# A change to a kernel

A Trainium2 kernel in Tile for eight cores. Each change is traced through the code before it is run; then its result is given, and at the end why.

## The inputs

From the reference program:

~~~python
D_MODEL = 2048
BATCH = 1
SEQ = 256
DEPTH = 1
HEAD_DIM = 64
A_HEADS = 16
A_KV_HEADS = 4
A_WINDOW = 128
A_BLOCK = 128
B_HEADS = 8
B_BLOCK = 256
B_TOPK = 3
B_QCHUNK = 32
C_HEADS = 8
C_LATENT = 128
IDX_HEADS = 8
IDX_DIM = 32
C_TOPK_MAX = 256
C_QCHUNK = 128
REL_BUCKETS = 32
REL_MAX_DIST = 2048
N_ATTN_HEADS = A_HEADS + B_HEADS + C_HEADS
PEER_HEADS = 8
PEER_KEYS = 128
PEER_N = PEER_KEYS * PEER_KEYS
PEER_QDIM = 256
PEER_TOPK = 16
PEER_TCHUNK = 128
EPS = 1e-6
NEG = -1e30
IN_SPLITS = (A_HEADS * HEAD_DIM, A_KV_HEADS * HEAD_DIM, A_KV_HEADS * HEAD_DIM,
             B_HEADS * HEAD_DIM, B_HEADS * HEAD_DIM, B_HEADS * HEAD_DIM,
             C_HEADS * HEAD_DIM, C_LATENT, IDX_HEADS * IDX_DIM, IDX_DIM, IDX_HEADS,
             D_MODEL, D_MODEL, D_MODEL)
IN_COLS = sum(IN_SPLITS)
kernel_name = "hybrid_gated_swa_moba_dsa_peer"
_drawn_inputs = setup_float32
def setup_float32(seed: int = 0) -> dict:
    key = jax.random.key(0)
    ks = jax.random.split(key, 18)
    def nrm(k, shape, scale):
        return jax.random.normal(k, shape, jnp.float32) * scale
    L = DEPTH
    return {
        "x": nrm(ks[0], (BATCH, SEQ, D_MODEL), 1.0),
        "rel_bias": nrm(ks[1], (REL_BUCKETS, N_ATTN_HEADS), 0.5),
        "g_mix": 1.0 + nrm(ks[2], (L, D_MODEL), 0.02),
        "w_in": nrm(ks[3], (L, D_MODEL, IN_COLS), D_MODEL ** -0.5),
        "a_sinks": nrm(ks[4], (L, A_HEADS), 0.5),
        "c_lat_gain": 1.0 + nrm(ks[5], (L, C_LATENT), 0.02),
        "c_w_uk": nrm(ks[6], (L, C_LATENT, C_HEADS, HEAD_DIM), C_LATENT ** -0.5),
        "c_w_uv": nrm(ks[7], (L, C_LATENT, C_HEADS, HEAD_DIM), C_LATENT ** -0.5),
        "w_br_a": nrm(ks[8], (L, A_HEADS * HEAD_DIM, D_MODEL), (A_HEADS * HEAD_DIM) ** -0.5),
        "w_br_b": nrm(ks[9], (L, B_HEADS * HEAD_DIM, D_MODEL), (B_HEADS * HEAD_DIM) ** -0.5),
        "w_br_c": nrm(ks[10], (L, C_HEADS * HEAD_DIM, D_MODEL), (C_HEADS * HEAD_DIM) ** -0.5),
        "w_out": nrm(ks[11], (L, D_MODEL, D_MODEL), D_MODEL ** -0.5),
        "g_ffn": 1.0 + nrm(ks[12], (L, D_MODEL), 0.02),
        "peer_w_q": nrm(ks[13], (L, D_MODEL, PEER_HEADS * PEER_QDIM), D_MODEL ** -0.5),
        "peer_sub_keys": nrm(ks[14], (L, PEER_HEADS, 2, PEER_KEYS, PEER_QDIM // 2), (PEER_QDIM // 2) ** -0.5),
        "peer_u": nrm(ks[15], (L, PEER_N, D_MODEL), D_MODEL ** -0.5),
        "peer_v": nrm(ks[16], (L, PEER_N, D_MODEL), 0.25),
        "g_final": 1.0 + nrm(ks[17], (D_MODEL,), 0.02),
    }
def setup_float32(seed=0):
    import zlib
    import numpy as np
    out = dict(_drawn_inputs(seed))
    spreads = {}
    factors = {'a_sinks': 23.462, 'c_lat_gain': 5.347, 'g_ffn': 10.319, 'g_final': 7.969}
    for name, (base, spread) in spreads.items():
        noise = np.random.default_rng([zlib.crc32(name.encode()), seed]).standard_normal(out[name].shape)
        drawn = base * np.exp(spread * noise) if base else spread * noise
        out[name] = __import__('jax').numpy.asarray(drawn.astype(out[name].dtype))
    for name, factor in factors.items():
        out[name] = (out[name] * factor).astype(out[name].dtype)
    return out
def setup_inputs():
    return {k: jnp.asarray(v).astype(jnp.bfloat16) for k, v in setup_float32(0).items()}
~~~

## The kernel

This version passes the check below. Parts that the changes do not touch are left out, as marked.

~~~python
import math
import numpy as np
import ml_dtypes
from concourse import bass, mybir
BF = mybir.dt.bfloat16
F32 = mybir.dt.float32
U32 = mybir.dt.uint32
ALU = mybir.AluOpType
AF = mybir.ActivationFunctionType
AX = mybir.AxisListType
ALLC = ("core_a", "core_b", "hbm")
GRP = [list(range(8))]
NEG = -1e30
EPS = 1e-6
def input_shard_spec():
    return {
# ... lines 17 to 19 left out
        "w_br_a": (None, None, ALLC),
        "w_br_b": (None, None, ALLC),
        "w_br_c": (None, None, ALLC),
# ... lines 23 to 35 left out
def _const_tables():
    bf = ml_dtypes.bfloat16
    cb = np.zeros((128, 128 * 3 + 512 + 512), np.float32)
    cb[:, 0:128] = np.eye(128)
    cb[:, 128:256] = np.eye(128)[::-1]
    cb[:, 256:384] = 2.0 * np.eye(128)
    for u in range(512):
        d = 255 - u
        if d >= 0:
            cb[_bucket(d), 384 + u] = 1.0
        else:
            cb[32, 384 + u] = NEG
        if d >= 128:
            cb[33, 384 + u] = NEG
    for r in range(4):
        for p in range(32):
            cb[p, 896 + r * 128 + 32 * r + p] = 1.0
# ... lines 53 to 60 left out
    caus = np.where(np.arange(256)[None, :] <= np.arange(256)[:, None], 0.0, NEG).astype(np.float32)
    sel = np.concatenate([eye, caus], axis=1)
    lanes = np.arange(128, dtype=np.float32)[None, :]
    io = np.repeat(np.arange(128), 32)[None, :].astype(bf)
    return cb.astype(bf), cf, eye, caus, lanes, io
def kernel(tc, ins, outs):
# ... lines 67 to 71 left out
    eye_d = nc.inline_tensor(eye_np, name="tab_eye")
    caus_d = nc.inline_tensor(caus_np, name="tab_caus")
# ... lines 74 to 76 left out
    def exchange(items):
        with tc.collective(replica_groups=GRP, shared_outs=[o for o, *_ in items], sems=1) as cc:
            (recv,) = cc.sems
            n = 0
            for o, i, kind, pat in items:
                n += cc.remote_dma_broadcast_einops(o, i, remote_sem=recv, **{kind: pat})
            cc.wait_inc(recv, n, acquire=[o for o, *_ in items])
    P0 = tc.sbuf_pool(name="p0", bufs=1)
    p0 = P0.__enter__()
    psc = tc.psum_pool(name="ps", bufs=1)
    ps = psc.__enter__()
    def ptr(nm="tr"):
        return ps.tile([128, 1024], BF, name=nm, tag="tr", bufs=2)
    def pmm(nm="mm"):
        return ps.tile([128, 512], F32, name=nm, tag="mm", bufs=3)
    def psm(nm="sm"):
        return ps.tile([128, 512], F32, name=nm, tag="sm", bufs=3)
# ... lines 94 to 100 stand in the diff
    gate = [None]
    def ld(dst, src, depth=4):
        i = nc.sync.dma_start(out=dst, in_=src)
        if len(flight) >= depth:
            tc.add_manual_dep(i.ins, flight[-depth].ins.name, DEP, reason="pace")
        if gate[0] is not None:
            tc.add_manual_dep(i.ins, gate[0].ins.name, DEP, reason="gate")
            gate[0] = None
        flight.append(i)
    def after(i):
        gate[0] = i
    x = p1.tile([128, 2, 2048], BF, name="x", tag="x")
    xv = ins["x"].rearrange("b (a p) d -> p (b a) d", p=128)
    cb = p0.tile([128, 1408], BF, name="cb")
    gv = p0.tile([18, 128], BF, name="gv")
    nc.scalar.dma_start(out=cb[:, 0:128], in_=cb_d[:, 0:128])
    ld(x[:, :, 0:1024], xv[:, :, 0:1024])
    nc.scalar.dma_start(out=gv[0:16, :], in_=ins["g_mix"].rearrange("l (k p) -> (l k) p", p=128))
    ld(x[:, :, 1024:2048], xv[:, :, 1024:2048])
    nc.scalar.dma_start(out=gv[16:18, :], in_=ins["g_ffn"].rearrange("l (k p) -> (l k) p", p=128))
    spid = nc.sync.partition_id()
    identb, antib, twoI = cb[:, 0:128], cb[:, 128:256], cb[:, 256:384]
    oh = cb[0:33, 384:896]
    cf = p0.tile([128, 256], F32, name="cf")
    selsum, hmask, iota16, identf = cf[:, 0:32], cf[:, 32:48], cf[:, 48:64], cf[:, 128:256]
    win = ins["w_in"].rearrange("l (k p) c -> p (l k) c", p=128)
    kcol = spid // 2 * 64
    def wcols(dst, width, col):
        ld(dst, win[:, :, bass.ds(col, width)])
    widx = p1.tile([128, 16, 53], BF, name="widx", tag="widx")
    wcols(widx[:], 53, spid * 53 + 3584)
    relo = p0.tile([33, 4], BF, name="relo")
    nc.vector.memset(relo[32:33, :], 1.0)
    rb = ins["rel_bias"]
    ld(relo[0:32, 0:2], rb[:, bass.ds(spid * 2, 2)])
    ld(relo[0:32, 2:3], rb[:, bass.ds(spid + 16, 1)])
    ld(relo[0:32, 3:4], rb[:, bass.ds(spid + 24, 1)])
    ld(cb[0:33, 384:1408], cb_d[0:33, 384:1408])
    ld(cf[:], cf_d[:, :])
    w3 = p1.tile([128, 16, 128], BF, name="wqbqc", tag="wqbqc")
# ... lines 141 to 152 stand in the diff
    wbrbc = p1.tile([128, 8, 256], BF, name="wbrbc")
    wq = p0.tile([128, 16, 256], BF, name="wq")
    UT = [p0.tile([128, 8, 16, 128], BF, name="UT%d" % b, tag="uv%d" % b) for b in range(2)]
    uns = {}
    def uload(i):
        uns[i] = p0.tile([128, 2048], BF, name="un", tag="un", bufs=3)
        ld(uns[i][:], uv[:, i, :])
    def u_steps(i, engs="VA"):
        for hf in range(2):
            pt = ptr("put")
            for k8 in range(8):
                k = hf * 8 + k8
                nc.tensor.transpose(pt[:, k8 * 128:k8 * 128 + 128], uns[i][:, k * 128:k * 128 + 128], identb)
                if k8 % 2:
                    yield
            dst = UT[i // 8][:, i % 8, hf * 8:hf * 8 + 8, :].rearrange("p a b -> p (a b)")
            if engs[hf] == "V":
                nc.vector.tensor_copy(dst, pt[:])
            else:
                nc.scalar.activation(dst, pt[:], AF.Copy)
    def utrans(i, engs="VA"):
        for _ in u_steps(i, engs):
            pass
    def rsqrt_mean(dst, src, n, w):
        tmp = p0.tile([128, w], F32, name="rstmp")
        nc.vector.tensor_scalar(tmp[:], src, 1.0 / n, EPS, op0=ALU.mult, op1=ALU.add)
        nc.gpsimd.tensor_tensor(dst, tmp[:], epsr[:, 0:w], ALU.pow)
    def row_broadcast(src, nm):
        dg = p0.tile([128, 2, 128], F32, name="dg" + nm)
        for a in range(2):
            nc.vector.tensor_scalar(dg[:, a, :], identf, src[:, a:a + 1], None, op0=ALU.mult)
        pb = psm("pb" + nm)
        nc.tensor.matmul(pb[:, 0:256], lhsT=onesf[:], rhs=dg[:].rearrange("p a c -> p (a c)"), start=True, stop=True)
        rbc = p0.tile([128, 256], F32, name="rbc" + nm)
        nc.scalar.activation(rbc[:], pb[:, 0:256], AF.Copy)
        return rbc
    fillq = []
    def fill(n):
        while n > 0 and fillq:
            if next(fillq[0], 0) == 0:
                fillq.pop(0)
            else:
# ... lines 195 to 209 stand in the diff
    pix = [psm("pix%d" % a) for a in range(2)]
    pj3 = pmm("pj3")
    def xt(q):
        pt = ptr("pxt")
        for k4 in range(4):
            for a in range(2):
                nc.tensor.transpose(pt[:, k4 * 256 + a * 128:k4 * 256 + a * 128 + 128], x[:, a, (4 * q + k4) * 128:(4 * q + k4 + 1) * 128], identb)
        for k4 in range(4):
            k = 4 * q + k4
            src = pt[:, k4 * 256:k4 * 256 + 256]
            nc.scalar.activation(xh[:, k, :], src, AF.Copy, scale=gT[:, k:k + 1])
            nc.vector.scalar_tensor_tensor(xl[:, k, :], src, gT[:, k:k + 1], xh[:, k, :], op0=ALU.mult, op1=ALU.subtract)
    def pixq(q):
        for k in range(4 * q, 4 * q + 4):
            for a in range(2):
                for half, src in enumerate((xh, xl)):
                    nc.tensor.matmul(pix[a][:, 0:53], lhsT=src[:, k, a * 128:(a + 1) * 128], rhs=widx[:, k, :],
                                     start=half == 0 and k == 0, stop=half == 1 and k == 15)
    def pj3q(q):
        for k in range(4 * q, 4 * q + 4):
# ... lines 230 to 288 stand in the diff
    wcols(wg[1][:], 256, spid * 256 + 6056)
    skn = p0.tile([128, 2, 128], BF, name="skn")
    ld(skn[:], ins["peer_sub_keys"].rearrange("l h a k d -> k (l h a) d"))
    iotaI = p0.tile([128, 16], F32, name="iotaI")
# ... lines 293 to 316 stand in the diff
    vsbt = p1.tile([128, 2, 128], BF, name="vsbt")
    def proj_steps(w, width, nm, done):
        p = pmm("pj" + nm)
        for k in range(16):
            nc.tensor.matmul(p[0:width, 0:256], lhsT=w[:, k, 0:width], rhs=xh[:, k, :], start=k == 0, stop=k == 15)
            yield 1
        done(p)
    def v_steps():
        p = pmm("pjv")
        for a in range(2):
            for k in range(16):
                nc.tensor.matmul(p[:, a * 128:a * 128 + 128], lhsT=xh[:, k, a * 128:(a + 1) * 128], rhs=w5[:, k, :], start=k == 0, stop=k == 15)
                if k % 2:
# ... lines 330 to 352 stand in the diff
        nc.tensor.transpose(pk[0:32, a * 128:a * 128 + 128], idxv[:, a, 384:416], identf)
    nc.vector.tensor_copy(ikT[:], pk[0:32, 0:256])
    iqT = p1.tile([32, 8, 32], F32, name="iqT")
    pq = psm("piq")
    for h in range(8):
        for a in range(2):
            nc.tensor.matmul(pq[0:32, h * 32:h * 32 + 32], lhsT=idxv[:, a, 128 + 32 * h:160 + 32 * h], rhs=sel[:, a, :], start=a == 0, stop=a == 1)
    nc.scalar.activation(iqT[:].rearrange("p h q -> p (h q)"), pq[0:32, 0:256], AF.Copy)
    pw = psm("piw")
    for a in range(2):
        nc.tensor.matmul(pw[:, 0:8], lhsT=sel4[:, a, :, :].rearrange("p h q -> p (h q)"), rhs=idxv[:, a, 416:424], start=a == 0, stop=a == 1)
    iwp = p1.tile([128, 2], F32, name="iwp")
    iwj = p1.tile([128, 2, 8], F32, name="iwj")
    for g in range(2):
        nc.vector.tensor_tensor_reduce(out=iwj[:, g, :], in0=pw[:, 0:8], in1=hmask[:, g * 8:g * 8 + 8], scale=1.0, scalar=0.0,
                                       op0=ALU.mult, op1=ALU.add, accum_out=iwp[:, g:g + 1])
    rl = p1.tile([128, 2, 256], F32, name="rl", tag="rl")
    pl = []
    for g in range(2):
# ... lines 372 to 404 stand in the diff
    rz = p1.tile([128, 8], F32, name="rz")
    ske = p1.tile([128, 4], F32, name="ske")
    def scores(hd, qt):
        s = psm("ps%d%d" % (hd, qt))
        n = 128 * (qt + 1)
        sv = s[:, 0:n]
        qs = slice(qt * 128, qt * 128 + 128)
        nc.tensor.matmul(sv, lhsT=antib, rhs=toep[:, hd, 256 - n:256], start=True, stop=False)
        if hd < 2:
            o = hd * 64
            nc.tensor.matmul(sv, lhsT=qa[o:o + 64, qs], rhs=ka[o:o + 64, 0:n], start=False, stop=True)
        elif hd == 2:
            nc.tensor.matmul(sv, lhsT=qb[:, qs], rhs=kb[:, 0:n], start=False, stop=True)
# ... lines 418 to 459 stand in the diff
        if hd < 3:
            vs = slice(64, 128) if hd == 2 else slice(0, 64)
            v0, v1 = vsbt[:, 0, vs], vsbt[:, 1, vs]
            o = 64 if hd == 1 else 0
            dst = py[o:o + 64, 0:256]
            nc.tensor.matmul(dst, lhsT=v0, rhs=pT[:, 0:256], start=True, stop=False)
            nc.tensor.matmul(dst[:, 128:256], lhsT=v1, rhs=pT[:, 256:384], start=False, stop=True)
# ... lines 467 to 530 stand in the diff
    ld(wout[:, 8:16, :], ins["w_out"].rearrange("l (k p) c -> p (l k) c", p=128)[:, 8:16, :])
    for i in range(2):
        uload(i)
    mg = p1.tile([128, 2, 256], BF, name="mg")
    mt = [p1.tile([128, 512], F32, name="mt%d" % ty, tag=("idx", "wqbqc", "wvv")[ty]) for ty in range(3)]
    def branch(ty):
        o = (slice(0, 128), slice(0, 64), slice(64, 128))[ty]
        w, yy = (wbra, yA) if ty == 0 else (wbrbc, yBC)
        p = pmm("pbr%d" % ty)
        for dt in range(2):
            for k in range(8):
                nc.tensor.matmul(p[:, dt * 256:dt * 256 + 256], lhsT=w[o, k, dt * 128:dt * 128 + 128], rhs=yy[o, k, :], start=k == 0, stop=k == 7)
        nc.vector.scalar_tensor_tensor(mt[ty][:], th[ty][:].rearrange("p a t -> p (a t)"), 1.0, p[:], op0=ALU.add, op1=ALU.mult)
    branch(0)
    branch(1)
# ... lines 546 to 554 stand in the diff
    ld(wq[:, 8:16, :], ins["peer_w_q"].rearrange("l (k p) c -> p (l k) c", p=128)[:, 8:16, :])
    uload(2)
    for i in range(2):
        utrans(i, "VA")
    zl = p0.tile([128, 2, 256], BF, name="zl")
    sq = p1.tile([128, 2, 256], F32, name="sq", tag="wqa")
    x2T = p0.tile([128, 2, 256], F32, name="x2T")
    px2 = [pmm("px2%d" % dt) for dt in range(2)]
    for dt in range(2):
        dst = px2[dt][:, 0:256]
        for a in range(2):
            nc.tensor.matmul(dst[:, a * 128:a * 128 + 128], lhsT=xo[:, a, dt * 128:dt * 128 + 128], rhs=twoI, start=a == 0, stop=False)
    for dt in range(2):
        dst = px2[dt][:, 0:256]
        for k in range(16):
            nc.tensor.matmul(dst, lhsT=wout[:, k, dt * 128:dt * 128 + 128], rhs=mga[:, k // 2, k % 2, :], start=False, stop=k == 15)
        nc.vector.tensor_scalar(zl[:, dt, :], dst, zsc[:, dt:dt + 1], None, op0=ALU.mult)
        nc.scalar.activation(sq[:, dt, :], dst, AF.Square, scale=0.5)
        nc.scalar.activation(x2T[:, dt, :], dst, AF.Copy, scale=0.5)
    pss = psm("pss")
# ... lines 575 to 577 left out
    ssl = p0.tile([128, 2], F32, name="ssl")
    zi = nc.vector.tensor_copy(ssl[:], pss[:, 0:2])
    P1.__exit__(None, None, None)
    P2 = tc.sbuf_pool(name="p2", bufs=1, reuse_waits="tile")
    p2 = P2.__enter__()
    za = p2.tile([128, 8, 2, 256], BF, name="za", tag="za")
    ssa = p0.tile([128, 8, 2], F32, name="ssa")
    exchange([(za[:], zl[:], "repeat", "R p a f -> S p R a f"),
              (ssa[:], ssl[:], "repeat", "R p f -> S p R f")])
    after(zi)
# ... lines 588 to 591 left out
    ss2 = p0.tile([128, 2], F32, name="ss2")
    nc.vector.reduce_sum(ss2[:], ssa[:].rearrange("p r a -> p a r"), axis=AX.X)
    r2 = p0.tile([128, 2], F32, name="r2")
    rsqrt_mean(r2[:], ss2[:], 2048, 2)
    MAN1.__exit__(None, None, None)
    SPM = tc.manual_schedule(engines={ET.SP, ET.PE})
    SPM.__enter__()
    pkt = ptr("pkt")
    for hf in range(2):
        nc.tensor.transpose(pkt[:, hf * 128:hf * 128 + 128], skn[:, hf, :], identb)
# ... lines 602 to 604 left out
    for hf in range(2):
        p = pmm("pwq")
        for k in range(16):
            nc.tensor.matmul(p[:, 0:256], lhsT=wq[:, k, hf * 128:hf * 128 + 128], rhs=zk(k), start=k == 0, stop=k == 15)
        nc.scalar.activation(qh[:, 0, hf, :], p[:, 0:256], AF.Copy)
        nc.vector.tensor_tensor(qh[:, 1, hf, :], p[:, 0:256], qh[:, 0, hf, :], ALU.subtract)
    rbc2 = row_broadcast(r2, "2")
    utrans(3)
    S = p2.tile([128, 2, 2, 128], F32, name="S", tag="S")
    slots = p2.tile([128, 2, 3, 16], BF, name="slots")
    for a in range(2):
        p = psm("psk")
        for hf in range(2):
            for hl in range(2):
                nc.tensor.matmul(p[:, hf * 128:hf * 128 + 128], lhsT=qh[:, hl, hf, a * 128:a * 128 + 128], rhs=kT[:, hf, :], start=hl == 0, stop=hl == 1)
        nc.scalar.activation(S[:, a, :, :].rearrange("p h k -> p (h k)"), p[:, 0:256], AF.Copy, scale=r2[:, a:a + 1])
    for a in range(2):
        v16 = p2.tile([128, 2, 16], F32, name="v16", tag="v16", bufs=2)
        i16 = p2.tile([128, 2, 16], U32, name="i16", tag="i16", bufs=2)
        if16 = p2.tile([128, 2, 16], F32, name="if16", tag="if16", bufs=2)
        for hf in range(2):
            wk = p2.tile([128, 128], F32, name="wk", tag="wk", bufs=2)
            nc.vector.max(v16[:, hf, 0:8], S[:, a, hf, :])
            nc.vector.max_index(i16[:, hf, 0:8], v16[:, hf, 0:8], S[:, a, hf, :])
            nc.vector.match_replace(wk[:], v16[:, hf, 0:8], S[:, a, hf, :], -3e38)
            nc.vector.max(v16[:, hf, 8:16], wk[:])
            nc.vector.max_index(i16[:, hf, 8:16], v16[:, hf, 8:16], wk[:])
        nc.vector.tensor_copy(if16[:], i16[:])
        cand = p2.tile([128, 16, 16], F32, name="cand", tag="cand", bufs=2)
        nc.vector.tensor_tensor(cand[:], v16[:, 0, :].unsqueeze(2).to_broadcast([128, 16, 16]), v16[:, 1, :].unsqueeze(1).to_broadcast([128, 16, 16]), ALU.add)
        cw = p2.tile([128, 256], F32, name="cw", tag="cw", bufs=2)
        cfl = cand[:].rearrange("p a b -> p (a b)")
        t16 = p2.tile([128, 16], F32, name="t16", tag="t16", bufs=2)
        pos = p2.tile([128, 16], U32, name="pos", tag="pos", bufs=2)
        nc.vector.max(t16[:, 0:8], cfl)
        nc.vector.max_index(pos[:, 0:8], t16[:, 0:8], cfl)
        nc.vector.match_replace(cw[:], t16[:, 0:8], cfl, -3e38)
        nc.vector.max(t16[:, 8:16], cw[:])
        nc.vector.max_index(pos[:, 8:16], t16[:, 8:16], cw[:])
        nm = p2.tile([128, 1], F32, name="nm", tag="nm", bufs=2)
        nc.vector.tensor_scalar(nm[:], t16[:, 0:1], -1.0, None, op0=ALU.mult)
        ge = p2.tile([128, 16], F32, name="ge", tag="ge", bufs=2)
        gz = p2.tile([128, 1], F32, name="gz", tag="gz", bufs=2)
        nc.scalar.activation(ge[:], t16[:], AF.Exp, bias=nm[:], accum_out=gz[:])
        nc.vector.reciprocal(gz[:], gz[:])
        nc.vector.tensor_scalar(slots[:, a, 2, :], ge[:], gz[:], None, op0=ALU.mult)
        pab = p2.tile([128, 2, 16], U32, name="pab", tag="pab", bufs=2)
        nc.vector.tensor_scalar(pab[:, 0, :], pos[:], 4, None, op0=ALU.logical_shift_right)
        nc.vector.tensor_scalar(pab[:, 1, :], pos[:], 15, None, op0=ALU.bitwise_and)
        pabf = p2.tile([128, 2, 16], F32, name="pabf", tag="pabf", bufs=2)
        nc.vector.tensor_copy(pabf[:], pab[:])
        for hf in range(2):
            eq = p2.tile([128, 16, 16], F32, name="eq", tag="eq", bufs=2)
            nc.vector.tensor_tensor(eq[:], pabf[:, hf, :].unsqueeze(2).to_broadcast([128, 16, 16]), iota16.unsqueeze(1).to_broadcast([128, 16, 16]), ALU.is_equal)
            nc.vector.tensor_tensor(eq[:], eq[:], if16[:, hf, :].unsqueeze(1).to_broadcast([128, 16, 16]), ALU.mult)
            with nc.allow_low_precision("small integers are exact in bf16"):
                nc.vector.reduce_sum(slots[:, a, hf, :], eq[:], axis=AX.X)
    io = p2.tile([128, 128, 32], BF, name="io", tag="io")
    ld(io[:].rearrange("p a b -> p (a b)"), io_d[0:1, :].to_broadcast([128, 4096]))
# ... lines 664 to 667 left out
    def a_steps(i):
        p = pmm("pA")
        for k in range(16):
            nc.tensor.matmul(p[:, 0:256], lhsT=UT[i // 8][:, i % 8, k, :], rhs=zk(k), start=k == 0, stop=k == 15)
            yield
        ag = p2.tile([128, 256], F32, name="ag", tag="ag", bufs=3)
        nc.vector.tensor_tensor(ag[:], p[:, 0:256], rbc2[:], ALU.mult)
        nc.scalar.activation(HA[:, i, :], ag[:], AF.Gelu_apprx_tanh)
    def g_steps():
        for c in range(8):
            oj = p2.tile([128, 128, 32], BF, name="oj", tag="oj", bufs=2)
# ... lines 679 to 685 left out
        for _ in range(n):
# ... lines 687 to 714 left out
    for i in range(GS, 16):
# ... lines 716 to 720 left out
        st = a_steps(i)
# ... lines 722 to 776 left out
~~~

## The check

Each version is built for the chip and then run in the instruction-level simulator with its race detector on. The run must end, and the outputs must be finite and agree with the reference within bounds. A version can fail by a data race, a semaphore race, a deadlock, NaN or inf, wrong values, a read of memory that it has not written, or a refusal by the build. The simulator fills memory that was never written with NaN and refuses most reads of bytes that still belong to an earlier tile. Tile gives a tile its slot at its first write; tiles of one tag take their slots in the order in which the code first writes them, while other ready work may be reordered; a deadlock over slots is found when the kernel is built. The race detector takes semaphore waits and drains, with what follows from them, as order. Queue order serves between TensorE's matmuls and transposes, except in the row-tile case below; on another engine it does not order a compute instruction's write after an earlier compute instruction's read, whatever the distance. It also counts as data races, when nothing orders them, two engines on one PSUM bank and 32-partition quadrant, reads included; two matmuls from different row tiles of one tiling mode into one bank and quadrant; and two Pool instructions in which different Q7 cores both read or both write the same 16 partitions, the cores being counted from each operand's start partition. A wait on an engine's compute instruction covers its earlier compute instructions. Most reads of SBUF or PSUM bytes last written under another tensor's name are refused, padding included.

## Change 1, to the kernel above

~~~diff
--- before.py
+++ after.py
@@ -94,7 +94,7 @@
     P1 = tc.sbuf_pool(name="p1", bufs=1)
     p1 = P1.__enter__()
     ET = mybir.EngineType
-    MAN1 = tc.manual_schedule(engines={ET.PE, ET.DVE, ET.Activation, ET.SP, ET.Pool})
+    MAN1 = tc.manual_schedule(engines={ET.PE, ET.DVE, ET.Activation, ET.SP})
     MAN1.__enter__()
     DEP = mybir.DependencyInfo(mybir.DependencyClass.Sync, mybir.DependencyReason.DATA)
     flight = []
@@ -141,12 +141,22 @@
     wcols(w3[:, :, 0:64], 64, spid * 64 + 1536)
     wcols(w3[:, :, 64:128], 64, spid * 64 + 3072)
     ld(cb[:, 128:384], cb_d[:, 128:384])
+    w1 = p1.tile([128, 16, 128], BF, name="wqa", tag="wqa")
+    wcols(w1[:], 128, spid * 128)
+    w2 = p1.tile([128, 16, 128], BF, name="wka", tag="wka")
+    wcols(w2[:, :, 0:64], 64, kcol + 1024)
+    sel = p0.tile([128, 2, 32], F32, name="sel")
+    ld(sel[:], eye_d[:, :].rearrange("(a p) c -> p a c", p=128)[:, :, bass.ds(spid * 32, 32)])
+    cmask = p0.tile([32, 256], F32, name="cmask")
+    ld(cmask[:], caus_d[bass.ds(spid * 32, 32), :])
     uv = ins["peer_u"].rearrange("l (i j) d -> j (l i) d", j=128)
     vv = ins["peer_v"].rearrange("l (i j) d -> j (l i) d", j=128)
     epsr = p0.tile([128, 2], F32, name="nhalf")
     nc.vector.memset(epsr[:], -0.5)
     onesf = p0.tile([128, 128], F32, name="onesf")
     nc.vector.memset(onesf[:], 1.0)
+    zero = p1.tile([128, 512], BF, name="zero", tag="th2")
+    nc.vector.memset(zero[:], 0.0)
     wg = [p1.tile([128, 16, 256], BF, name="wg%d" % ty, tag="wg", bufs=2) for ty in range(2)]
     xo = p1.tile([128, 2, 256], BF, name="xo")
     wbra = p1.tile([128, 8, 256], BF, name="wbra")
@@ -195,15 +205,21 @@
                 n -= 1
     def fill_all():
         fill(10 ** 9)
-    junk = p1.tile([128, 4, 1024], BF, name="junk", tag="wout")
-    junk2 = p1.tile([128, 2048], F32, name="junk2", tag="wg", bufs=2)
-    ssx = p0.tile([128, 4], F32, name="ssx")
-    nc.gpsimd.tensor_tensor(junk2[:, 0:1024], x[:, 1, 0:1024], x[:, 1, 0:1024], ALU.mult)
-    nc.scalar.activation(junk[:, 0, :], x[:, 0, 0:1024], AF.Square, accum_out=ssx[:, 0:1])
+    warm = psm("warm")
+    for _ in range(11):
+        nc.tensor.matmul(warm[:], lhsT=zero[:, 0:128], rhs=zero[:], start=True, stop=True)
+    junk = p1.tile([128, 2, 2, 1024], BF, name="junk", tag="wout")
+    ssx = p0.tile([128, 2, 2], F32, name="ssx")
+    def stats(hf):
+        x0, x1 = x[:, 0, hf * 1024:hf * 1024 + 1024], x[:, 1, hf * 1024:hf * 1024 + 1024]
+        nc.scalar.activation(junk[:, 0, hf, :], x0, AF.Square, accum_out=ssx[:, 0, hf:hf + 1])
+        nc.vector.scalar_tensor_tensor(junk[:, 1, hf, :], x1, 1.0, x1, op0=ALU.mult, op1=ALU.mult, accum_out=ssx[:, 1, hf:hf + 1])
+    stats(0)
     pg = ptr("pgv")
     nc.tensor.transpose(pg[:, 0:18], gv[:], identb[0:18, 0:18])
     gT = p0.tile([128, 18], F32, name="gT")
     nc.vector.tensor_copy(gT[:], pg[:, 0:18])
+    stats(1)
     zsc = p0.tile([128, 2], F32, name="zsc")
     xh = p1.tile([128, 16, 256], BF, name="xh")
     xl = p1.tile([128, 16, 256], BF, name="xl", tag="xl")
@@ -230,59 +246,48 @@
             nc.tensor.matmul(pj3[:, 0:256], lhsT=w3[:, k, :], rhs=xh[:, k, :], start=k == 0, stop=k == 15)
     xt(0)
     xt(1)
-    pixq(0)
-    xt(2)
     pv = psm("pval")
     nc.tensor.matmul(pv[0:4, 0:512], lhsT=relo[0:33, :], rhs=oh, start=True, stop=True)
-    pixq(1)
-    nc.gpsimd.tensor_tensor(junk2[:, 1024:2048], x[:, 1, 1024:2048], x[:, 1, 1024:2048], ALU.mult)
+    xt(2)
+    ss1 = p0.tile([128, 2], F32, name="ss1")
+    nc.vector.tensor_tensor(ss1[:], ssx[:, :, 0], ssx[:, :, 1], ALU.add)
+    r = p0.tile([128, 2], F32, name="r")
+    rsqrt_mean(r[:], ss1[:], 2048, 2)
+    pixq(0)
+    pj3q(0)
     xt(3)
     vsb = p1.tile([4, 512], BF, name="vsb")
+    pixq(1)
+    pj3q(1)
+    pixq(2)
+    pj3q(2)
+    pixq(3)
+    ixs = p1.tile([128, 2, 53], F32, name="ixs")
+    for a in range(2):
+        li = nc.vector.tensor_scalar(ixs[:, a, :], pix[a][:, 0:53], r[:, a:a + 1], None, op0=ALU.mult)
+    idx = p1.tile([128, 2, 8, 53], F32, name="idx", tag="idx")
     nc.vector.tensor_copy(vsb[:], pv[0:4, 0:512])
     nc.vector.memset(vsb[0:2, 0:128], NEG)
-    nc.scalar.activation(junk[:, 1, :], x[:, 0, 1024:2048], AF.Square, accum_out=ssx[:, 1:2])
-    nc.vector.reduce_sum(ssx[:, 2:3], junk2[:], axis=AX.X)
-    pixq(2)
-    pj3q(0)
-    pj3q(1)
-    pixq(3)
-    ss1 = p0.tile([128, 2], F32, name="ss1")
-    nc.vector.tensor_tensor(ss1[:, 0:1], ssx[:, 0:1], ssx[:, 1:2], ALU.add)
-    nc.vector.tensor_copy(ss1[:, 1:2], ssx[:, 2:3])
-    r = p0.tile([128, 2], F32, name="r")
-    rsqrt_mean(r[:], ss1[:], 2048, 2)
-    ixs = p1.tile([128, 2, 53], F32, name="ixs")
-    for a in range(2):
-        li = nc.vector.tensor_scalar(ixs[:, a, :], pix[a][:, 0:53], r[:, a:a + 1], None, op0=ALU.mult)
-    idx = p1.tile([128, 2, 8, 53], F32, name="idx", tag="idx")
     exchange([(idx[:], ixs[:], "repeat", "R p a f -> S p a R f")])
     idxv = idx[:].rearrange("p a r f -> p a (r f)")
     va = val_d[:, :]
     toep = p1.tile([128, 4, 256], BF, name="toep", tag="widx")
     ld(val_d[:, :], vsb[:])
-    w1 = p1.tile([128, 16, 128], BF, name="wqa", tag="wqa")
-    wcols(w1[:], 128, spid * 128)
-    sel = p0.tile([128, 2, 32], F32, name="sel")
-    ld(sel[:], eye_d[:, :].rearrange("(a p) c -> p a c", p=128)[:, :, bass.ds(spid * 32, 32)])
-    w2 = p1.tile([128, 16, 128], BF, name="wka", tag="wka")
-    wcols(w2[:, :, 0:64], 64, kcol + 1024)
-    cmask = p0.tile([32, 256], F32, name="cmask")
-    ld(cmask[:], caus_d[bass.ds(spid * 32, 32), :])
+    after(li)
+    w4 = p1.tile([128, 16, 64], BF, name="wkb", tag="wkb")
+    wcols(w4[:], 64, spid * 64 + 2048)
+    w5 = p1.tile([128, 16, 128], BF, name="wvv", tag="wvv")
+    wcols(w5[:, :, 0:64], 64, kcol + 1280)
     ld(toep[:], bass.AP(tensor=va.tensor, offset=va.offset, ap=[[1, 128], [512, 4], [1, 256]]))
+    wcols(w5[:, :, 64:128], 64, spid * 64 + 2560)
     cgain = p0.tile([128, 128], BF, name="cgain")
     ld(cgain[:], ins["c_lat_gain"][:, :].to_broadcast([128, 128]))
     wuk2 = p0.tile([128, 2, 64], BF, name="wuk2")
     ukv = ins["c_w_uk"].rearrange("l c h d -> c (l h) d")
     ld(wuk2[:, 0:1, :], ukv)
     ld(wuk2[:, 1:2, :], ukv)
-    after(li)
-    w4 = p1.tile([128, 16, 64], BF, name="wkb", tag="wkb")
-    wcols(w4[:], 64, spid * 64 + 2048)
     snk = p0.tile([128, 2], BF, name="snk")
     ld(snk[:], ins["a_sinks"][:, :].to_broadcast([128, 2]))
-    w5 = p1.tile([128, 16, 128], BF, name="wvv", tag="wvv")
-    wcols(w5[:, :, 0:64], 64, kcol + 1280)
-    wcols(w5[:, :, 64:128], 64, spid * 64 + 2560)
     wuv = p0.tile([128, 1, 64], BF, name="wuv")
     ld(wuv[:], ins["c_w_uv"].rearrange("l c h d -> c (l h) d"))
     wcols(wg[0][:], 256, spid * 256 + 4008)
@@ -293,24 +298,27 @@
     ld(iotaI[:], lanes_d[0:1, bass.ds(spid * 16, 16)].to_broadcast([128, 16]))
     gfin = p0.tile([128, 256], BF, name="gfin")
     ld(gfin[:], ins["g_final"][:].unsqueeze(0).to_broadcast([128, 256]))
-    pj3q(2)
     pj3q(3)
     rbc = row_broadcast(r, "1")
     nc.vector.tensor_scalar(zsc[:], gT[:, 16:18], 0.5, None, op0=ALU.mult)
     sel4 = p1.tile([128, 2, 4, 32], F32, name="sel4")
     nc.vector.tensor_copy(sel4[:], sel[:].unsqueeze(2).to_broadcast([128, 2, 4, 32]))
-    for k in range(16):
-        nc.tensor.matmul(pj3[64:128, 256:512], lhsT=w3[:, k, 64:128], rhs=xl[:, k, :], start=k == 0, stop=k == 15)
+    def scaled(dst, src, sc, n0, n1, nm):
+        t = p1.tile([128, 256], F32, name="st" + nm, tag="gt", bufs=3)
+        nc.scalar.activation(t[n0:n1, :], src, AF.Copy, scale=sc)
+        nc.gpsimd.tensor_tensor(dst, t[n0:n1, :], rbc[n0:n1, :], ALU.mult)
     qb = p1.tile([64, 256], BF, name="qb")
-    nc.vector.scalar_tensor_tensor(qb[:], pj3[0:64, 0:256], 0.125, rbc[0:64, :], op0=ALU.mult, op1=ALU.mult)
     qcf = p1.tile([128, 256], F32, name="qcf")
     qch = p1.tile([128, 2, 256], BF, name="qch")
-    qcl = p1.tile([128, 256], F32, name="qcl", tag="gt", bufs=2)
-    nc.vector.scalar_tensor_tensor(qcf[64:128, :], pj3[64:128, 0:256], 0.125, rbc[64:128, :], op0=ALU.mult, op1=ALU.mult)
-    nc.vector.scalar_tensor_tensor(qcl[64:128, :], pj3[64:128, 256:512], 0.125, rbc[64:128, :], op0=ALU.mult, op1=ALU.mult)
-    nc.vector.tensor_tensor(qcf[64:128, :], qcf[64:128, :], qcl[64:128, :], ALU.add)
-    nc.vector.tensor_copy(qch[64:128, 0, :], qcf[64:128, :])
-    nc.vector.tensor_tensor(qch[64:128, 1, :], qcf[64:128, :], qch[64:128, 0, :], ALU.subtract)
+    def pj3_steps():
+        for k in range(16):
+            nc.tensor.matmul(pj3[64:128, 256:512], lhsT=w3[:, k, 64:128], rhs=xl[:, k, :], start=k == 0, stop=k == 15)
+            yield 1
+        nc.scalar.activation(qcf[64:128, :], pj3[64:128, 256:512], AF.Copy)
+        nc.vector.tensor_tensor(qcf[64:128, :], pj3[64:128, 0:256], qcf[64:128, :], ALU.add)
+        nc.vector.scalar_tensor_tensor(qcf[64:128, :], qcf[64:128, :], 0.125, rbc[64:128, :], op0=ALU.mult, op1=ALU.mult)
+        nc.gpsimd.tensor_copy(qch[64:128, 0, :], qcf[64:128, :])
+        nc.gpsimd.tensor_tensor(qch[64:128, 1, :], qcf[64:128, :], qch[64:128, 0, :], ALU.subtract)
     qa = p1.tile([128, 256], BF, name="qa")
     ka = p1.tile([128, 256], BF, name="ka")
     kb = p1.tile([64, 256], BF, name="kb")
@@ -330,23 +338,34 @@
                     yield 1
             nc.scalar.activation(vsbt[:, a, :], p[:, a * 128:a * 128 + 128], AF.Copy, scale=r[:, a:a + 1])
     th = [p1.tile([128, 2, 256], F32, name="th%d" % ty, tag=("wkb", "rl", "th2")[ty]) for ty in range(3)]
+    late = []
+    def flush_tanh():
+        while late:
+            ty, dt, gt = late.pop(0)
+            nc.scalar.activation(th[ty][:, dt, :], gt[:], AF.Tanh)
     def gate_steps(ty):
         for dt in range(2):
             p = pmm("pgt")
             for k in range(16):
                 nc.tensor.matmul(p[:, 0:256], lhsT=wg[ty][:, k, dt * 128:dt * 128 + 128], rhs=xh[:, k, :], start=k == 0, stop=k == 15)
                 yield 1
-            gt = p1.tile([128, 256], F32, name="gt", tag="gt", bufs=2)
-            nc.vector.tensor_tensor(gt[:], p[:, 0:256], rbc[:], ALU.mult)
-            nc.scalar.activation(th[ty][:, dt, :], gt[:], AF.Tanh, scale=0.5)
+            gt = p1.tile([128, 256], F32, name="gt", tag="gt", bufs=3)
+            nc.scalar.activation(gt[:], p[:, 0:256], AF.Copy, scale=0.5)
+            nc.gpsimd.tensor_tensor(gt[:], gt[:], rbc[:], ALU.mult)
+            if late:
+                flush_tanh()
+            late.append((ty, dt, gt))
     nc.gpsimd.tensor_copy(w2[:, :, 64:128], w2[:, :, 0:64])
-    fillq.append(proj_steps(w1, 128, "1", lambda p: nc.vector.scalar_tensor_tensor(qa[:], p[:, 0:256], 0.125, rbc[:], op0=ALU.mult, op1=ALU.mult)))
-    fillq.append(proj_steps(w2, 128, "2", lambda p: nc.vector.tensor_tensor(ka[:], p[:, 0:256], rbc[:], ALU.mult)))
-    fillq.append(proj_steps(w4, 64, "4", lambda p: nc.vector.tensor_tensor(kb[:], p[0:64, 0:256], rbc[0:64, :], ALU.mult)))
+    for _ in proj_steps(w1, 128, "1", lambda p: scaled(qa[:], p[:, 0:256], 0.125, 0, 128, "1")):
+        pass
+    scaled(qb[:], pj3[0:64, 0:256], 0.125, 0, 64, "3")
+    fillq.append(proj_steps(w2, 128, "2", lambda p: scaled(ka[:], p[:, 0:256], 1.0, 0, 128, "2")))
+    fillq.append(proj_steps(w4, 64, "4", lambda p: scaled(kb[:], p[0:64, 0:256], 1.0, 0, 64, "4")))
     fillq.append(v_steps())
+    fillq.append(pj3_steps())
     fillq.append(gate_steps(0))
     fillq.append(gate_steps(1))
-    fill(16)
+    fill(12)
     ikT = p1.tile([32, 256], F32, name="ikT")
     pk = psm("pik")
     for a in range(2):
@@ -372,33 +391,13 @@
         pl.append(psm("plg"))
         nc.tensor.matmul(pl[g][:, 0:256], lhsT=iqT[:, 4 * g:4 * g + 4, :].rearrange("p h q -> p (h q)"), rhs=ikT[:], start=True, stop=True)
         nc.vector.tensor_scalar(rl[:, g, :], pl[g][:, 0:256], 0.0, iwp[:, g:g + 1], op0=ALU.max, op1=ALU.mult)
-    ssc = p1.tile([128, 2], F32, name="ssc")
-    cj = p1.tile([128, 128], F32, name="cj")
-    fill(4)
+    fill(6)
     psc2 = psm("psc")
     for g in range(2):
         nc.tensor.matmul(psc2[0:32, 0:256], lhsT=selsum, rhs=rl[:, g, :], start=g == 0, stop=g == 1)
     sc = p1.tile([32, 256], F32, name="sc")
     nc.vector.tensor_tensor(sc[:], psc2[0:32, 0:256], cmask[:], ALU.add)
     m8 = p1.tile([32, 8], F32, name="m8")
-    for rnd in range(8):
-        nc.vector.max(m8[:], sc[:])
-        nc.vector.match_replace(sc[:], m8[:], sc[:], -3e38)
-        fill(6)
-    mk = p1.tile([32, 256], BF, name="mk")
-    mi = nc.vector.tensor_scalar(mk[:], sc[:], -2e38, NEG, op0=ALU.is_gt, op1=ALU.mult)
-    mka = p1.tile([32, 8, 256], BF, name="mka", tag="wqa")
-    exchange([(mka[:], mk[:], "repeat", "R p f -> S p R f")])
-    after(mi)
-    ld(wbra[:], ins["w_br_a"].rearrange("l (k p) c -> p (l k) c", p=128))
-    ld(wbrbc[0:64, :, :], ins["w_br_b"].rearrange("l (k p) c -> p (l k) c", p=64))
-    ld(wbrbc[64:128, :, :], ins["w_br_c"].rearrange("l (k p) c -> p (l k) c", p=64))
-    ld(xo[:], xv[:, :, bass.ds(spid * 256, 256)])
-    for a in range(2):
-        nc.vector.tensor_tensor_reduce(out=cj[:], in0=idxv[:, a, 0:128], in1=idxv[:, a, 0:128], scale=1.0, scalar=0.0,
-                                       op0=ALU.mult, op1=ALU.add, accum_out=ssc[:, a:a + 1])
-    rc = p1.tile([128, 2], F32, name="rc")
-    rsqrt_mean(rc[:], ssc[:], 128, 2)
     mx = p1.tile([128, 8], F32, name="mx")
     ngm = p1.tile([128, 8], F32, name="ngm")
     zz = p1.tile([128, 8], F32, name="zz")
@@ -418,42 +417,46 @@
         else:
             for x1, x2_ in ((0, 0), (0, 1), (1, 0)):
                 nc.tensor.matmul(sv, lhsT=qab[:, x1, qs], rhs=cnT[:, x2_, 0:n], start=False, stop=False)
-            for rr in range(4):
-                nc.tensor.matmul(sv, lhsT=cb[0:32, 896 + rr * 128:1024 + rr * 128], rhs=mka[:, qt * 4 + rr, 0:n], start=False, stop=rr == 3)
         return sv
-    def softmax(hd, qt, sv):
-        n = 128 * (qt + 1)
+    def smax(hd, qt):
         c = hd * 2 + qt
-        nc.vector.reduce_max(mx[:, c:c + 1], sv, axis=AX.X)
+        nc.vector.reduce_max(mx[:, c:c + 1], sv[hd, qt], axis=AX.X)
         if hd < 2:
             nc.vector.tensor_scalar(ngm[:, c:c + 1], mx[:, c:c + 1], snk[:, hd:hd + 1], -1.0, op0=ALU.max, op1=ALU.mult)
         else:
             nc.vector.tensor_scalar(ngm[:, c:c + 1], mx[:, c:c + 1], -1.0, None, op0=ALU.mult)
-        pr = p1.tile([128, 256], BF, name="pr%d%d" % (hd, qt), tag="pr", bufs=4)
-        nc.scalar.activation(pr[:, 0:n], sv, AF.Exp, bias=ngm[:, c:c + 1], accum_out=zz[:, c:c + 1])
-        if hd < 2:
-            nc.scalar.activation(ske[:, c:c + 1], snk[:, hd:hd + 1], AF.Exp, bias=ngm[:, c:c + 1])
-        return pr
-    def normalize(hd, prs):
+    def sexp(hd):
+        for qt in range(2):
+            n = 128 * (qt + 1)
+            c = hd * 2 + qt
+            pr[hd, qt] = p1.tile([128, 256], BF, name="pr%d%d" % (hd, qt), tag="pr", bufs=4)
+            nc.scalar.activation(pr[hd, qt][:, 0:n], sv[hd, qt], AF.Exp, bias=ngm[:, c:c + 1], accum_out=zz[:, c:c + 1])
+            if hd < 2:
+                nc.scalar.activation(ske[:, c:c + 1], snk[:, hd:hd + 1], AF.Exp, bias=ngm[:, c:c + 1])
+    def norm(hd, eng=None):
         c = hd * 2
         if hd < 2:
             nc.vector.tensor_tensor(zz[:, c:c + 2], zz[:, c:c + 2], ske[:, c:c + 2], ALU.add)
         nc.vector.reciprocal(rz[:, c:c + 2], zz[:, c:c + 2])
         for qt in range(2):
             n = 128 * (qt + 1)
-            nc.vector.tensor_scalar(prs[qt][:, 0:n], prs[qt][:, 0:n], rz[:, c + qt:c + qt + 1], None, op0=ALU.mult)
+            (eng or nc.gpsimd).tensor_scalar(pr[hd, qt][:, 0:n], pr[hd, qt][:, 0:n], rz[:, c + qt:c + qt + 1], None, op0=ALU.mult)
     ya_l = p1.tile([128, 256], BF, name="ya_l")
     yb_l = p1.tile([64, 256], BF, name="yb_l")
     yc_l = p1.tile([128, 256], BF, name="yc_l")
     yA = p1.tile([128, 8, 256], BF, name="yA", tag="x")
     yBC = p1.tile([128, 8, 256], BF, name="yBC", tag="wka")
-    def ptrans(hd, prs):
+    def ptrans(hd, fast=False):
+        prs = (pr[hd, 0], pr[hd, 1])
         pp = ptr("ppt%d" % hd)
         nc.tensor.transpose(pp[:, 0:128], prs[0][:, 0:128], identb)
         nc.tensor.transpose(pp[:, 128:256], prs[1][:, 0:128], identb)
         nc.tensor.transpose(pp[:, 256:384], prs[1][:, 128:256], identb)
         pT = p1.tile([128, 384], BF, name="pT%d" % hd, tag="pT", bufs=2)
-        nc.vector.tensor_copy(pT[:], pp[:, 0:384])
+        if fast:
+            nc.vector.tensor_copy(pT[:], pp[:, 0:384])
+        else:
+            nc.scalar.activation(pT[:], pp[:, 0:384], AF.Copy)
         return pT
     def values(hd, pT):
         py = psm("py%d" % hd)
@@ -467,64 +470,125 @@
             return nc.scalar.activation(yb_l[:] if hd == 2 else ya_l[o:o + 64, :], dst, AF.Copy)
         nc.tensor.matmul(py[:, 0:256], lhsT=cnh[:, 0, 0, :], rhs=pT[:, 0:256], start=True, stop=False)
         nc.tensor.matmul(py[:, 128:256], lhsT=cnh[:, 0, 1, :], rhs=pT[:, 256:384], start=False, stop=True)
-        oc = p1.tile([128, 256], BF, name="oc")
+        oc = p1.tile([128, 256], BF, name="oc", tag="pr", bufs=4)
         nc.scalar.activation(oc[:], py[:, 0:256], AF.Copy)
         py2 = psm("py2")
         nc.tensor.matmul(py2[64:128, 0:256], lhsT=wuv[:, 0, :], rhs=oc[:], start=True, stop=True)
         return nc.scalar.activation(yc_l[64:128, :], py2[64:128, 0:256], AF.Copy)
-    sA = [scores(0, 0), scores(0, 1)]
-    pA0 = [softmax(0, q, sA[q]) for q in range(2)]
+    ssc = p1.tile([128, 2], F32, name="ssc")
+    cj = p1.tile([128, 128], F32, name="cj")
+    rc = p1.tile([128, 2], F32, name="rc")
     cn = p1.tile([128, 2, 128], F32, name="cn")
     cnh = p1.tile([128, 2, 2, 128], BF, name="cnh")
+    cnT = p1.tile([128, 2, 256], BF, name="cnT")
+    wukT = p1.tile([128, 128], BF, name="wukT")
+    qab = p1.tile([128, 2, 256], BF, name="qab")
+    def top(n):
+        for _ in range(n):
+            nc.vector.max(m8[:], sc[:])
+            yield 1
+            nc.vector.match_replace(sc[:], m8[:], sc[:], -3e38)
+            yield 1
+    tg = top(8)
+    def t64(n=1):
+        for _ in range(n):
+            next(tg, 0)
+    pr = {}
+    sv = {}
+    def mxop(hd, qt):
+        nc.vector.reduce_max(mx[:, hd * 2 + qt:hd * 2 + qt + 1], sv[hd, qt], axis=AX.X)
+    t64(2)
+    fill(20)
+    for a in range(2):
+        nc.vector.tensor_tensor_reduce(out=cj[:], in0=idxv[:, a, 0:128], in1=idxv[:, a, 0:128], scale=1.0, scalar=0.0,
+                                       op0=ALU.mult, op1=ALU.add, accum_out=ssc[:, a:a + 1])
+        t64()
+    rsqrt_mean(rc[:], ssc[:], 128, 2)
+    t64()
+    for qt in range(2):
+        sv[0, qt] = scores(0, qt)
+    fill(6)
     for a in range(2):
         nc.vector.scalar_tensor_tensor(cn[:, a, :], idxv[:, a, 0:128], rc[:, a:a + 1], cgain[:], op0=ALU.mult, op1=ALU.mult)
-        nc.scalar.activation(cnh[:, 0, a, :], cn[:, a, :], AF.Copy)
+        nc.gpsimd.tensor_copy(cnh[:, 0, a, :], cn[:, a, :])
         nc.gpsimd.tensor_tensor(cnh[:, 1, a, :], cn[:, a, :], cnh[:, 0, a, :], ALU.subtract)
-    fill(6)
-    sB = [scores(1, 0), scores(1, 1)]
-    normalize(0, pA0)
-    pA1 = [softmax(1, q, sB[q]) for q in range(2)]
-    tA0 = ptrans(0, pA0)
+        t64()
+    for qt in range(2):
+        smax(0, qt)
+        t64()
+    fill(8)
+    sv[1, 0] = scores(1, 0)
+    sexp(0)
+    t64()
+    smax(1, 0)
+    t64()
+    fill(8)
+    sv[1, 1] = scores(1, 1)
     pct = ptr("pct")
     for a in range(2):
         for hl in range(2):
             nc.tensor.transpose(pct[:, hl * 256 + a * 128:hl * 256 + a * 128 + 128], cnh[:, hl, a, :], identb)
     nc.tensor.transpose(pct[:, 512:640], wuk2[:].rearrange("p a d -> p (a d)"), identb)
-    cnT = p1.tile([128, 2, 256], BF, name="cnT")
+    norm(0)
+    t64()
+    smax(1, 1)
+    t64()
+    fill(8)
     nc.scalar.activation(cnT[:].rearrange("p a t -> p (a t)"), pct[:, 0:512], AF.Copy)
-    wukT = p1.tile([128, 128], BF, name="wukT")
-    nc.vector.tensor_copy(wukT[:], pct[:, 512:640])
+    nc.scalar.activation(wukT[:], pct[:, 512:640], AF.Copy)
+    sexp(1)
+    t64()
+    tA0 = ptrans(0)
+    fill(6)
+    sv[2, 0] = scores(2, 0)
+    t64()
+    norm(1)
+    sv[2, 1] = scores(2, 1)
+    smax(2, 0)
     values(0, tA0)
+    t64(20)
+    mk = p1.tile([32, 256], BF, name="mk")
+    mi = nc.vector.tensor_scalar(mk[:], sc[:], -2e38, NEG, op0=ALU.is_gt, op1=ALU.mult)
+    mka = p1.tile([32, 8, 256], BF, name="mka", tag="wout")
+    exchange([(mka[:], mk[:], "repeat", "R p f -> S p R f")])
+    after(mi)
+    ld(wbra[:], ins["w_br_a"].rearrange("l (k p) c -> p (l k) c", p=128))
+    ld(wbrbc[0:64, :, :], ins["w_br_b"].rearrange("l (k p) c -> p (l k) c", p=64))
+    wg.append(p1.tile([128, 16, 256], BF, name="wg2", tag="wg", bufs=2))
+    wcols(wg[2][:], 256, spid * 256 + (4008 + 2048 * 2))
+    ld(wbrbc[64:128, :, :], ins["w_br_c"].rearrange("l (k p) c -> p (l k) c", p=64))
+    ld(xo[:], xv[:, :, bass.ds(spid * 256, 256)])
+    smax(2, 1)
+    sexp(2)
+    fill(4)
     pqa = psm("pqab")
     for hl in range(2):
         nc.tensor.matmul(pqa[:, 0:256], lhsT=wukT[64:128, :], rhs=qch[64:128, hl, :], start=hl == 0, stop=hl == 1)
-    qab = p1.tile([128, 2, 256], BF, name="qab")
     nc.scalar.activation(qab[:, 0, :], pqa[:, 0:256], AF.Copy)
     nc.vector.tensor_tensor(qab[:, 1, :], pqa[:, 0:256], qab[:, 0, :], ALU.subtract)
-    normalize(1, pA1)
-    tA1 = ptrans(1, pA1)
+    tA1 = ptrans(1)
     fill(4)
-    sB = [scores(2, 0), scores(2, 1)]
-    pB = [softmax(2, q, sB[q]) for q in range(2)]
+    norm(2)
     values(1, tA1)
-    sC = [scores(3, 0)]
-    pC = [softmax(3, 0, sC[0])]
-    sC.append(scores(3, 1))
-    normalize(2, pB)
-    pC.append(softmax(3, 1, sC[1]))
-    tB = ptrans(2, pB)
-    fill(4)
+    for qt in range(2):
+        sv[3, qt] = scores(3, qt)
+    tB = ptrans(2)
+    fill(6)
     values(2, tB)
     exchange([(yA[:], ya_l[:], "repeat", "R p f -> S p R f"),
               (yBC[0:64, :, :], yb_l[:], "repeat", "R p f -> S p R f")])
-    normalize(3, pC)
-    tC = ptrans(3, pC)
-    fill(4)
+    for qt in range(2):
+        for rr in range(4):
+            nc.tensor.matmul(sv[3, qt], lhsT=cb[0:32, 896 + rr * 128:1024 + rr * 128], rhs=mka[:, qt * 4 + rr, 0:128 * (qt + 1)], start=False, stop=rr == 3)
+        smax(3, qt)
+    sexp(3)
+    norm(3, nc.vector)
+    fill(12)
+    tC = ptrans(3, True)
+    fill(6)
     ci = values(3, tC)
     exchange([(yBC[64:128, :, :], yc_l[64:128, :], "repeat", "R p f -> S p R f")])
     fill_all()
-    wg.append(p1.tile([128, 16, 256], BF, name="wg2", tag="wg", bufs=2))
-    wcols(wg[2][:], 256, spid * 256 + (4008 + 2048 * 2))
     wout = p1.tile([128, 16, 256], BF, name="wout", tag="wout")
     after(ci)
     ld(wout[:, 0:8, :], ins["w_out"].rearrange("l (k p) c -> p (l k) c", p=128)[:, 0:8, :])
@@ -546,9 +610,15 @@
     nc.vector.tensor_tensor(mt[0][:], mt[0][:], mt[1][:], ALU.add)
     fillq.append(gate_steps(2))
     fill_all()
+    flush_tanh()
     mga = p1.tile([128, 8, 2, 256], BF, name="mga", tag="xl")
-    branch(2)
-    mgi = nc.vector.tensor_tensor(mg[:].rearrange("p a t -> p (a t)"), mt[0][:], mt[2][:], ALU.add)
+    p = pmm("pbr2")
+    for dt in range(2):
+        d = slice(dt * 256, dt * 256 + 256)
+        for k in range(8):
+            nc.tensor.matmul(p[:, d], lhsT=wbrbc[64:128, k, dt * 128:dt * 128 + 128], rhs=yBC[64:128, k, :], start=k == 0, stop=k == 7)
+        nc.vector.scalar_tensor_tensor(mt[2][:, d], th[2][:, dt, :], 1.0, p[:, d], op0=ALU.add, op1=ALU.mult)
+        mgi = nc.vector.tensor_tensor(mg[:, dt, :], mt[0][:, d], mt[2][:, d], ALU.add)
     exchange([(mga[:], mg[:], "repeat", "R p a f -> S p R a f")])
     after(mgi)
     ld(wq[:, 0:8, :], ins["peer_w_q"].rearrange("l (k p) c -> p (l k) c", p=128)[:, 0:8, :])
~~~

### Trace

1. Hunks in order.
 - MAN1 drops Pool from the manual engines.
 - Loads of `w1`, `w2[:, :, 0:64]`, `sel` and `cmask` move up. New `zero` (bf16 [128,512], tag "th2").
 - 11 warm-up matmuls into `psm("warm")`. `junk2` goes. `junk` is [128,2,2,1024] and `ssx` is [128,2,2]; statistics run on ACT and DVE.
 - `pv`, `pixq`, `pj3q`, the `r` computation and the loads are reordered.
 - `scaled` is added (tag "gt", bufs 3: ACT, then Pool). The low half of `pj3` becomes `pj3_steps`.
 - `gate_steps` defers its Tanh through `late` and `flush_tanh`. Fill queue and fill counts change.
 - Top-k becomes the generator `top`, stepped by `t64`. `mka` moves to tag "wout", `oc` to tag "pr". Softmax is split into `smax`, `sexp` and `norm`. Mask matmuls come after `values(2)`. `wg[2]` loads early.
 - `flush_tanh()` is added after the `gate_steps(2)` fill. `branch(2)` is written out by halves.

2. PSUM tag "sm", 3 slots. First writes run `warm`, `pv`, `pix0`, `pix1`. `pix1` needs `warm`'s slot, which is free after its 11 matmuls. `pb1` needs one more: `vsb`'s copy of `pv` stands before `row_broadcast` in DVE order and needs no later instruction. Closed.

3. `zero` is written by `nc.vector.memset(zero[:], 0.0)` over all 512 columns before the warm-up reads it. Its tag passes to `th[2]`, first written after the `gate_steps(2)` matmuls, long after the warm-up. Closed.

4. Statistics: `stats(0)` writes `ssx[:, 0, 0:1]` and `ssx[:, 1, 0:1]`; `stats(1)` writes column 1 of each. `ss1 = ssx[:, :, 0] + ssx[:, :, 1]` therefore has all four inputs, and equals sums over 2048 columns for each a. `junk` is 2*2*1024*2 = 8192 bytes, as before. Closed.

5. `pj3`: the ACT read of `pj3[0:64, 0:256]` for `qb` follows `pj3q(3)`. The later group on `pj3[64:128, 256:512]` begins with `start=True`, which by the Trainium skill's PSUM page clears bits and not data over the bank and the written quadrants; the group in columns 0:256 has ended. `qcf[64:128]` is ACT-written before DVE adds to it, with one PSUM input. Pool's operands (`t`, `rbc`, `qcf`, `qch`) are all SBUF. Closed.

6. Fill counts. After the direct `proj_steps(w1)`, the queue holds w2 16, w4 16, v 2*8=16, pj3 16, gate0 32, gate1 32: boundaries at 16, 32, 48, 64, 96, 128. Running totals are 12, 18, 38, 44, 52, 60, 68, 74, then 78, 82, 88, 100, 106, then `fill_all`.
 - `scores(0, qt)` stands at 38: `ka`, finished past 16, exists.
 - `scores(2, 0)` stands at 74: `kb` is finished past 32.
 - `values(0, tA0)` at 74: both halves of `vsbt`, past 48, exist.
 - `pqa` at 78 reads `qch`, finished past 64. Closed.

7. Does the early `wg[2]` load deadlock? It takes `wg[0]`'s slot ("wg", 2 slots), written at count 74, while gate0 ends past 96, inside `fill(12)`. SP waits there for PE. Before that fill PE needs the `mka` exchange, which stands before the `wg[2]` load, and `xh`, `qa` and the like. The loads behind `wg[2]` (`wbrbc[64:128]`, `xo`) are used only after `fill_all`. No cycle appears in the printed lines.

8. Top-k: `top(8)` has 16 yields. Calls before the 20: 2, 2, 1, 2, 2, 1, 1, 1, 1, 1, 1 = 15. `t64(20)` runs the rest, so the eighth `match_replace` precedes `mk`. `m8` and `sc` stay in DVE program order with Tile's dependencies. Closed.

9. "sm" later: `sv[0,0]`, `sv[0,1]` and `sv[1,0]` are live together; `sexp(0)` frees two before `sv[1,1]`. `sv[2,0]` and `sv[2,1]` come after `sexp(1)`, with `py0` third. `sv[3,0]` and `sv[3,1]` stay open while `py2` takes the third slot; each slot is one bank, so no other group's start clears their bits before the mask matmuls. Closed.

10. "pr", 4 slots: `pr[2,*]` reuse `pr[0,*]`, read by `ptrans(0)`; `pr[3,*]` reuse `pr[1,*]`, read by `ptrans(1)`; `oc` reuses `pr[2,0]`, read by `ptrans(2)`. All readers are earlier. "wout": `junk`, `mka`, `wout` in that order; `mka`'s last reads precede `after(ci)`. Closed.

11. Deferred Tanh: does every half of `th` exist when it is read? The writer is only `nc.scalar.activation(th[ty][:, dt, :], gt[:], AF.Tanh)` inside `flush_tanh`. By hand:
 - gate0 dt0: `late` empty; append (0,0).
 - gate0 dt1: flush (0,0); append (0,1).
 - gate1 dt0: flush (0,1); append (1,0).
 - gate1 dt1: flush (1,0); append (1,1).
 `fill_all()` then ends with (1,1) still in `late`.

12. What stands between that `fill_all()` and the reader? `wout`, `after(ci)`, two `ld`s of it, two `uload`s, `mg`, `mt`, the definition of `branch`, `branch(0)`, `branch(1)`. None calls `flush_tanh`. `branch(0)` is complete, since (0,0) and (0,1) were flushed. `branch(1)` reads `th[1][:].rearrange("p a t -> p (a t)")`, all 512 columns, but only `th[1][:, 0, :]` has been written.
 The write of `th[1][:, 1, :]` comes when `gate_steps(2)` dt0 finds `late` non-empty, and `fillq.append(gate_steps(2))` stands after `branch(1)`. The added `flush_tanh()` is later still. Reordering cannot help: DVE and ACT are manual, and Tile treats the later write as a write after the read.

13. What is in those bytes? `th[1]` has tag "rl", taken from `rl` ([128, 2, 256] F32, 2048 bytes, the same size). Both `rl[:, g, :]` halves were written by the `tensor_scalar` over `pl[g]`. Columns 256:512 therefore hold `rl`'s g=1 data under another tensor's name: finite, stale, and refused by the check.

14. Remaining places. "gt", 3 slots: at most two `gt` tiles are live, so the extra slot serves. The written-out `branch(2)` has `flush_tanh()` before it, so `th[2]` is complete; its DVE read of the first half and the dt1 matmuls share a bank, which Tile serialises.

15. Weighing: slots, banks and fill counts close. One fault is certain on every schedule: `branch(1)` reads `th[1][:, 1, :]` one flush too early, from bytes last written as `rl`. The forecast is a refused read of another tile's data; if that read were allowed, wrong values would follow.

Verdict before the run: it reads memory that it has not written, or goes out of bounds (chance of passing: 4 in 100).

### Result

The version read memory that it had not written, or went out of bounds.

~~~text
concourse.bass_interp.WorkerFailure: Worker process crashed during simulation: 1 (exit code 1), 2 (exit code 1), 3 (exit code 1), 4 (exit code 1), 5 (exit code 1), 6 (exit code 1), 7 (exit code 1), 8 (exit code 1)
Worker 1 raised RuntimeError: Attempt to read data for sbuf tensor th1_390 (id: 61) accessed memory that's potentially conflicting with
- rl_460 (line 388, id: 69)
(The other workers' errors are in this exception's `raised`, and on stderr.)
~~~

## Trying a fix

Steps 11 to 13 found this fault: `th1_390` is `th[1]`, whose second half still holds bytes of `rl_460` when `branch(1)` reads it. The repair must supply the pending Tanh after the gate fills and before that reader; the later flush already covers `th[2]`.

~~~diff
--- before.py
+++ after.py
@@ -606,4 +606,5 @@
                 nc.tensor.matmul(p[:, dt * 256:dt * 256 + 256], lhsT=w[o, k, dt * 128:dt * 128 + 128], rhs=yy[o, k, :], start=k == 0, stop=k == 7)
         nc.vector.scalar_tensor_tensor(mt[ty][:], th[ty][:].rearrange("p a t -> p (a t)"), 1.0, p[:], op0=ALU.add, op1=ALU.mult)
+    flush_tanh()
     branch(0)
     branch(1)
~~~

After `fill_all()`, `late` holds only `(1, 1)`; the new flush writes `th[1][:, 1, :]`, so `branch(1)` reads 512 written columns. `gate_steps(2)` then starts with an empty `late`, and its own two halves are flushed by its second pass and the existing call. No tile or slot is added. The remaining risk is a later race or deadlock that the refused read hid; the traced slots and banks make that less likely. Chance of passing: 84 in 100.

The patched version passed the check.

The run confirms that with the (1, 1) Tanh issued before `branch(0)` the version passes in the simulator; the patched version was not run on a chip. The patch cures the fault by supplying the missing data. It gives up only that Tanh's deferral into `gate_steps(2)`. Directly after the `fill_all()` that ends gate 1 is another place by the code. No other hunk of the change was tested alone.

## Why change 1 failed

The deciding rule, that most reads of bytes last written under another tensor's name are refused, comes from the check and the message. A chip would be harmed too: by the code, `branch(1)` would multiply in stale `rl` values instead of the Tanh.

The starting kernel issued `nc.scalar.activation(th[ty][:, dt, :], gt[:], AF.Tanh, scale=0.5)` inside each half, so each half was written before its reader.

The trace in hindsight. The forecast before the run was right, and by the real cause. Steps 11 and 12 decided it and hold; step 13 named the other tensor. Recounted: fill totals 12, 18, 38, 44, 52, 60, 68, 74, 78, 82, 88, 100, 106; queue boundaries 16, 32, 48, 64, 96, 128; 15 steps of the top-k generator before `t64(20)`. The patched version leaves the slot, bank, early `wg[2]` load and top-k lines as they were, so its pass settles those doubts for the simulator. Step 7 rested on the printed lines alone.

To carry over. When a change defers a write into a queue that the next producer flushes, run the queue by hand to its last entry and check that a flush stands before the first reader of the bytes which that entry writes.
